# A change to a kernel

A Trainium2 kernel in Tile. Each change is traced through the code before it is run; then its result is given, and at the end why.

## The inputs

From the reference program:

~~~python
D_MODEL = 1024
BATCH = 1
SEQ = 512
DEPTH = 1
PLE_DIM = 256
D_MIX = D_MODEL
D_SSM = D_MIX // 2
SSM_GROUP = 16
N_SSM_GROUPS = D_SSM // SSM_GROUP
SSM_STATE = 64
D_SGU = D_MIX - D_SSM
SGU_CHUNK = 128
N_SGU_HEADS = 4
SGU_HEAD_DIM = D_SGU // N_SGU_HEADS
D_IN = D_SSM + 2 * D_SGU
PEER_HEADS = 8
PEER_NKEYS = 128
PEER_NEXPERTS = PEER_NKEYS * PEER_NKEYS
PEER_TOPK = 16
PEER_HALF = 128
PEER_QDIM = 2 * PEER_HALF
PEER_BLOCK = 128
EPS = 1e-6
_first_inputs = first_inputs
_narrow_inputs = first_inputs
DEPTH_2 = 2
N_META = 16
GRID_W = 64
BLOCK = 128
FRONT_PAD = BLOCK - N_META
D_FF = 4 * D_MODEL
A_HEADS = 4
A_DK = 128
A_DV = 128
A_CHUNK = 64
A_CONV = 5
A_QKW = A_HEADS * A_DK
A_VW = A_HEADS * A_DV
B_HEADS = 8
B_KV = 2
B_HD = 64
B_WIN = 128
B_QW = B_HEADS * B_HD
B_KVW = B_KV * B_HD
C_HEADS = 8
C_KV = 2
C_HD = 128
C_QW = C_HEADS * C_HD
C_KVW = C_KV * C_HD
ROPE_THETA = 10000.0
MIX_AB = A_VW + B_QW
IN_AB = sum(AB_SIZES)
IN_C = C_QW + 2 * C_KVW
def setup_inputs(seed=0):
    out = dict(first_inputs(seed))
    for name, value in second_inputs(seed + 1).items():
        if name != "x":
            out[name + "_2"] = value
    return out
def setup_inputs(seed=0):
    import zlib
    import numpy as np
    out = dict(_drawn_inputs(seed))
    spreads = {}
    factors = {'s5_a_re': 4.34,
     'attn_norm_g_2': 3.61,
     'a_out_norm_g_2': 7.008,
     'b_q_norm_g_2': 8.0,
     'b_k_norm_g_2': 8.0,
     'b_sink_2': 8.0,
     'c_q_norm_g_2': 8.0,
     'c_k_norm_g_2': 8.0}
    for name, (base, spread) in spreads.items():
        noise = np.random.default_rng([zlib.crc32(name.encode()), seed]).standard_normal(out[name].shape)
        drawn = base * np.exp(spread * noise) if base else spread * noise
        out[name] = __import__('jax').numpy.asarray(drawn.astype(out[name].dtype))
    for name, factor in factors.items():
        out[name] = (out[name] * factor).astype(out[name].dtype)
    return out
~~~

## The kernel

This version passes the check below. Parts that the changes do not touch are left out, as marked.

~~~python
# ... lines 1 to 4 stand in the diff
import concourse.tile as tile
from concourse import mybir
from concourse.bass_utils import run_bass_kernel_spmd
F32 = mybir.dt.float32
F32R = mybir.dt.float32r
I32 = mybir.dt.int32
U32 = mybir.dt.uint32
AF = mybir.ActivationFunctionType
ALU = mybir.AluOpType
AX = mybir.AxisListType
PSUM = bass.MemoryType.PSUM
# ... lines 16 to 23 left out
T5 = [(0, 0, 16)] + [(i + 1, 16 + 128 * i, 128) for i in range(4)]
# ... lines 25 to 49 left out
def _constants():
# ... lines 51 to 60 left out
        same = (r[:, None] // 32) == (r[None, :] // 32)
# ... lines 62 to 78 left out
    row = np.concatenate([meta, np.repeat(np.arange(8), 64)]).astype(f)
# ... lines 80 to 83 left out
    for n, v in enumerate((np.cos(ang).astype(f), np.sin(ang).astype(f))):
# ... lines 85 to 88 left out
def _pack(i):
# ... lines 90 to 112 left out
    a["vecs"] = _c(np.concatenate([_cols(v) for _, v in ch], axis=1))
# ... lines 114 to 129 left out
    row = [("a_log", i["a_log_2"]), ("dt_bias", i["dt_bias_2"]), ("sink", i["b_sink_2"][0])]
    a["rows"] = _c(np.concatenate([_rows(v) for _, v in row], axis=1))
# ... lines 132 to 149 left out
class Ctx:
    def tokens(self, total):
        self.T = total
        self.nb, self.hn = (1, 512) if total <= 512 else (2, total // 2)
        self.tiles = T4 if total == 512 else T5
    def pool(self, name, side):
        return self.tc.tile_pool(name=name, bufs=1, side=side, reuse_waits="tile")
    def enter(self, name, side):
        cm = self.pool(name, {"left": "right", "right": "left"}[side] if self.turned else side)
        p = cm.__enter__()
        self.opened[name] = cm, p
        return p
    def leave(self, *names):
        for n in names:
            self.opened.pop(n)[0].__exit__(None, None, None)
# ... lines 165 to 173 stand in the diff
        with self.pool("raw%d" % n, "right") as pool:
            self.raw = lambda dtype=F32: pool.tile([128, 1024], dtype, name="w_raw", bufs=n)
            yield
    @contextmanager
    def work(self):
        with self.tc.tile_pool(name="small", bufs=2, side="right", reuse_waits="tile") as self.small:
            with self.pool("norm", "right") as self.norms:
                yield
    def norm(self, name, bufs=1):
        return self.norms.tile([128, 528], F32, name=name, bufs=bufs)[:, :self.T]
# ... lines 184 to 201 stand in the diff
        nc.vector.scalar_tensor_tensor(y, a, 1.5, y, op0=ALU.add, op1=ALU.mult)
    return y
def exp_exact(c, out, x, n):
    nc, sp = c.nc, c.small
    xc = sp.tile([128, n], F32, name="ex_x", bufs=1)
    nc.vector.tensor_scalar(xc, x, 88.0, -87.0, op0=ALU.min, op1=ALU.max)
    ki = sp.tile([128, n], I32, name="ex_i", bufs=1)
    nc.vector.tensor_scalar(ki, xc, 1.4426950408889634, None, op0=ALU.mult)
    kf = sp.tile([128, n], F32, name="ex_k", bufs=1)
# ... lines 211 to 213 left out
    p = sp.tile([128, n], F32, name="ex_p", bufs=1)
# ... lines 215 to 218 left out
    ef = sp.tile([128, n], I32, name="ex_e", bufs=1)
    nc.vector.tensor_scalar(ef, kf, 127.0, 8388608.0, op0=ALU.add, op1=ALU.mult)
    nc.vector.tensor_tensor(out, p, ef.bitcast(F32), ALU.mult)
def split(c, src, hi, lo, scale=None):
    nc = c.nc
    if scale is None:
        nc.scalar.activation(hi, src, AF.Copy)
        nc.vector.tensor_tensor(lo, src, hi.bitcast(F32), ALU.subtract)
    else:
        nc.scalar.activation(hi, src, AF.Copy, scale=scale)
        nc.vector.scalar_tensor_tensor(lo, src, scale, hi.bitcast(F32), op0=ALU.mult, op1=ALU.subtract)
def weights(c, src, nk, n):
# ... lines 231 to 233 left out
    hi = c.wp.tile([128, 1024], F32R, name="w_hi", bufs=2)[:, :nk * n]
    lo = c.wp.tile([128, 1024], F32R, name="w_lo", bufs=2)[:, :nk * n]
    split(c, raw, hi, lo)
    return [t.rearrange("p (k n) -> p k n", k=nk) for t in (hi, lo)]
def product(c, ps, parts, first=True, last=True, n=None, late=1):
# ... lines 239 to 241 left out
    for i, (st, mv, a, b) in enumerate(order):
# ... lines 243 to 245 left out
def token_stats(c, acc, width):
    nc, n = c.nc, len(c.tiles)
    ps = c.aux()
    for j, t0, sz in c.tiles:
        nc.tensor.matmul(ps[:sz, j:j + 1], lhsT=acc[:, t0:t0 + sz], rhs=c.ones[:, 0:1], start=True, stop=True)
    v = c.small.tile([128, n], F32, name="ts_v")
    sz = c.tiles[0][2]
# ... lines 253 to 258 left out
    return newton_rsqrt(c, v, n)
def along_tokens(c, col):
    nc = c.nc
    dg = c.norm("sq", 2)
    ps = [c.aux() for _ in range(c.nb)]
    for j, t0, sz in c.tiles:
        nc.vector.tensor_scalar(dg[:sz, t0:t0 + sz], c.ident[:sz, :sz], col[:sz, j:j + 1], None, op0=ALU.mult)
        at = t0
# ... lines 267 to 285 left out
    ps = along_tokens(c, col)
    row = c.norm(name)
# ... lines 288 to 293 left out
        self.row, self.held, self.hold = None, [], hold
# ... lines 295 to 302 left out
def pair_split(c, pool, name, bufs=1, chunks=8):
    t = pool.tile([128, 2, chunks, c.T], F32R, name=name, bufs=bufs)
    return t[:, 0], t[:, 1]
class S5:
# ... lines 307 to 316 left out
    def transition(self):
# ... lines 318 to 336 left out
        ki = tmp.tile([128, 128], I32, name="ki")
# ... lines 338 to 355 left out
        nr, den, t0, t1 = sm("nr"), sm("den"), sm("t0"), sm("t1")
# ... lines 357 to 416 left out
        same = self.outer.tile([128, 32], F32, name="same")
# ... lines 418 to 434 left out
        ps = c.aux().rearrange("p (r i m) -> p r i m", r=4, i=4)
# ... lines 436 to 443 left out
def s5_states(c, pool, xs, S, hf):
# ... lines 445 to 453 left out
    for s, ere, eim in quarters:
        ps = [c.aux().rearrange("p (a n) -> p a n", a=4) for _ in range(2)]
# ... lines 456 to 483 left out
        ps = c.aux().rearrange("p (a n) -> p a n", a=4)
# ... lines 485 to 500 left out
def mix_layer(c):
    nc, d = c.nc, c.d
    tt = nc.vector.tensor_tensor
    with c.pool("mix", "right") as pool:
# ... lines 505 to 507 left out
        with c.pool("s5", "right") as s5p:
# ... lines 509 to 511 left out
            with c.pool("s5t", "right") as tmp:
# ... lines 513 to 526 left out
                for m in range(4):
                    ps = c.mm()
# ... lines 529 to 546 left out
                banks = [c.mm()[:, 0] for _ in range(4)]
                for what, step in [(o[0], int(o[1])) for o in V_ORDER]:
                    if what == "v":
                        for t in range(4):
                            s = slice(128 * t, 128 * t + 128)
                            for k2 in range(2):
                                k = 2 * step + k2
                                for n, (a, b) in enumerate(PASSES):
                                    nc.tensor.matmul(banks[t], lhsT=xg[b][:, k, s], rhs=w[a][:, k2],
# ... lines 556 to 567 left out
                for t in range(4):
                    for hd in range(4):
                        nc.scalar.activation(vn[:, hd, t], banks[t][:, 128 * hd:128 * hd + 128], AF.Gelu, scale=col[:, t:t + 1],
                                             accum_out=mean[:, 4 * hd + t:4 * hd + t + 1])
            sp, u, states = c.enter("s5s", "right"), [], []
            for what, step in [(o[0], int(o[1])) for o in U_ORDER]:
                if what == "u":
                    ps = c.mm()
# ... lines 576 to 583 left out
                elif what == "s":
                    states.append(s5_states(c, sp, xs, S, step))
# ... lines 586 to 593 left out
            hi = pool.tile([128, 4, 512], F32R, name="vn")
            um = []
            for k in range(4):
                square_sum(c, acc, k, u[k])
                um.append((hi[:, k], pool.tile([128, 512], F32R, name="u", bufs=5)))
                split(c, u[k], *um[k], scale=c.vec("g_sgu", k))
            row, _ = token_rows(c, acc, 512, "row")
            c.h = [h.tile([128, 528], F32, name="h", bufs=9)[:, 16:] for h in [c.enter("h", "left")] for _ in range(8)]
            held = {}
            def half(m, k0, pair):
# ... lines 604 to 607 left out
                ps = c.mm()
# ... lines 609 to 616 left out
            for what, step in [(o[0], int(o[1])) for o in OUT_ORDER]:
                if what == "p":
                    first_half(step)
                elif what == "s":
                    states.append(s5_states(c, sp, xs, S, step))
                else:
                    s5_outputs(c, sp, xs, S, step, states[step], ys)
            c.leave("s5s", "s5o")
        with c.pool("glu", "right") as gp:
# ... lines 626 to 631 left out
            for un in range(2):
                w = weights(c, d["w_glu"][un], 4, 256)
                for m2 in range(2):
                    m = 2 * un + m2
                    s = slice(128 * m2, 128 * m2 + 128)
                    ps = c.mm()
# ... lines 638 to 657 left out
def sgu_norm(c, vn, mean):
# ... lines 659 to 666 left out
    r = newton_rsqrt(c, var, 16)
# ... lines 668 to 677 left out
    ps = c.aux()
    nc.tensor.matmul(ps, lhsT=c.ones, rhs=wb[:, 0].rearrange("p h t -> p (h t)"), start=True, stop=True)
# ... lines 680 to 686 left out
        ps = c.aux()
# ... lines 688 to 695 left out
DENSE = 384
BLOCK = 32
# ... lines 698 to 710 left out
def peer(c, acc, hn):
    nc, d = c.nc, c.d
    tt = nc.vector.tensor_tensor
    n, blocks = DENSE, DENSE // BLOCK
    with c.pool_d("peer_d") as dram, c.pool("gel", "left") as gelp:
        rows = Own(c, gelp)
        w_q = [weights(c, d["wq"][k], 8, 128) for k in range(2)]
        low = [c.raw(F32R) for _ in range(4)]
        high = [rows.rows(F32R) for _ in range(4)]
# ... lines 720 to 724 left out
        for k in range(2):
            w = w_q[k]
            ps = c.mm()
# ... lines 728 to 738 left out
        g_all = dram.tile([128, blocks, 128, BLOCK], F32, name="g_all")
        first = [s + 8 for s in range(120) if (s + 1) * EARLY // 120 > s * EARLY // 120]
        early = {}
        def reach(a):
            w = weights(c, d["U"][a], 8, 128)
            ps = c.mm()
# ... lines 745 to 748 left out
        def ahead(k):
            for _ in range(min(k, len(first) - len(early))):
# ... lines 751 to 754 left out
        with c.pool("sel", "right") as sel:
            at = sel.tile([128, n], F32, name="at")
# ... lines 757 to 766 left out
            with c.pool("stage", "right") as sp:
                scatter_gates(c, sp, at, bt, gt, g_all, beside)
        ahead(128)
        with c.pool("ga", "right") as gp:
# ... lines 771 to 773 left out
            def prepare(s, ga):
# ... lines 775 to 779 left out
                if s % 4 == 0:
                    gates[0] = gp.tile([128, blocks, 4, BLOCK], F32, name="g", bufs=2)
                    nc.sync.dma_start(gates[0], g_all[:, :, s:s + 4])
                f = gp.tile([128, n], F32, name="f", bufs=FS)
                by = lambda t: t.rearrange("p (b t) -> p b t", b=blocks)
# ... lines 785 to 795 left out
            held = [c.aux()[:, None, :] for _ in range(HELD)]
# ... lines 797 to 799 left out
            for g in range(16):
                if g < 15:
                    nxt = pair()
                for m in range(8):
# ... lines 804 to 810 left out
                    ps = held[m] if keep else c.mm()
# ... lines 812 to 827 left out
class Own:
    def __init__(self, c, pool):
        self.c, self.done, self.ready, self.chosen = c, 0, 0, 0
# ... lines 831 to 834 left out
        self.ids = pool.tile([128, 128], I32, name="own_ids")
# ... lines 836 to 844 left out
    def choose(self, e16):
        nc, s = self.c.nc, slice(self.chosen, self.chosen + 32)
        nc.vector.tensor_copy(self.ids[:, s], e16.rearrange("p h s -> p (h s)"))
        self.ready, self.chosen = self.chosen, self.chosen + 32
    def use(self, i, r, at=None):
        nc = self.c.nc
        stt = nc.vector.scalar_tensor_tensor
        one = slice(i % 128, i % 128 + 1)
# ... lines 853 to 865 left out
    def go(self, k, place):
        nc, i0 = self.c.nc, self.done
        k = min(k, (256 if self.ready == 128 else self.ready) - i0)
# ... lines 869 to 873 left out
        ids = held[:, :k].bitcast(I32)
# ... lines 875 to 883 left out
    def add(self):
# ... lines 885 to 887 left out
        for q in range(2):
            ps = c.mm()[:, 0]
# ... lines 890 to 895 left out
def retrieve(c, tk, hk, rows, go, ahead, first):
# ... lines 897 to 910 left out
    def keys_of(h, s16, i16):
# ... lines 912 to 914 left out
        for k in range(2):
# ... lines 916 to 919 left out
            ps = c.mm()
# ... lines 921 to 934 left out
    def pairs_of(h2, s16, i16):
        both = slice(h2, h2 + 2)
# ... lines 937 to 953 left out
        for t in (3, 0, 1, 2):
# ... lines 955 to 964 left out
            nc.vector.tensor_reduce(e_all[:, t, both].rearrange("p h s -> p (h s)"), hit, axis=AX.X, op=ALU.add)
            ahead(1)
            go(GO_T)
        rows.choose(e_all[:, 3, both])
    new = lambda: (tk.tile([128, 4, 2, 2, 16], F32, name="s16", bufs=2), tk.tile([128, 4, 2, 2, 16], U32, name="i16", bufs=2))
    before = None
    for h2 in range(0, 10, 2):
        now = new()
        if h2 < 8:
            keys_of(h2, *now)
            ahead(2)
        if before:
            pairs_of(h2 - 2, *before)
            go(GO_H)
        if h2 < 8:
            keys_of(h2 + 1, *now)
            ahead(2)
            go(GO_H)
        before = now
# ... lines 984 to 991 left out
    rows.ready = 128
    nc.scalar.activation(rows.gate, g_one[:, 3].rearrange("p h s -> p (h s)"), AF.Copy)
    return e_all, g_one
def by_slot(c, tk, e16, gate, s, at, bt, gt):
    nc = c.nc
    ps = c.aux()
# ... lines 998 to 1000 left out
    ei = tk.tile([128, 128], I32, name="ei", bufs=2)
    e2 = tk.tile([128, 2, 128], I32, name="e2", bufs=2)
# ... lines 1003 to 1007 left out
def scatter_gates(c, sp, at, bt, gt, g_all, beside):
    nc = c.nc
    iota = sp.tile([128, 128], F32, name="iota")
    nc.sync.dma_start(iota, c.d["c_iota"])
    each = iota[:, None, :].to_broadcast([128, 4, 128])
    for blk in range(DENSE // BLOCK):
        stage = sp.tile([128, 128, BLOCK], F32, name="stage", bufs=2)
        for f in range(0, BLOCK, 4):
            t = BLOCK * blk + f
            ps = c.aux()
            hot = sp.tile([128, 2, 4, 128], F32, name="hot", bufs=HOTS)
            for k, v in enumerate((bt, at)):
# ... lines 1020 to 1031 left out
def per_layer(c, acc, hg):
# ... lines 1033 to 1035 left out
    hi = held.tile([128, 8, 528], F32R, name="xhi")
    lo = []
    old = c.dram.tile([128, 8, 528], F32, name="h_old")
    with c.pool("ple", "right") as pool:
        px = pool.tile([128, 2, 512], F32, name="px")
        nc.sync.dma_start(px, d["pT"])
        pp = pair_split(c, pool, "pp", chunks=2)
        for k in range(2):
            split(c, px[:, k], pp[0][:, k], pp[1][:, k])
        proj = pool.tile([128, 8, 512], F32, name="proj")
        def projections(un):
            w = weights(c, d["w_proj"][un], 2, 512)
            for m4 in range(4):
                s = slice(128 * m4, 128 * m4 + 128)
                ps = c.mm()
                product(c, ps, [((w[0][:, k, s], w[1][:, k, s]), (pp[0][:, k], pp[1][:, k])) for k in range(2)])
                nc.scalar.activation(proj[:, 4 * un + m4], ps[:, 0], AF.Copy)
        def gates(m):
            w = weights(c, d["w_gate"][m], 8, 128)
            ps = c.mm()
            product(c, ps, [((w[0][:, k], w[1][:, k]), (hg[0][:, k], hg[1][:, k])) for k in range(8)])
            return ps
        ps = gates(0)
        for un in range(2):
            projections(un)
        row, _ = token_rows(c, acc, 1024, "row")
        sums = c.norm("acc"), held.tile([128, 528], F32, name="acc2")
# ... lines 1063 to 1068 left out
        both = pool.tile([128, 8], F32, name="both")
        tt(both, c.vecs("g_fin"), c.vecs("g_fin"), ALU.mult)
        nc.vector.tensor_scalar(both, both, EPS, None, op0=ALU.add)
        tt(both, both, newton_rsqrt(c, both, 8), ALU.mult)
# ... lines 1073 to 1075 left out
        nc.scalar.activation(hi[:, :, :16], meta[:, 2], AF.Copy)
        for m in range(8):
# ... lines 1078 to 1086 left out
            if m == 7:
                nc.scalar.activation(hi[:, m, 16:], h, AF.Copy, scale=gain[:, m:m + 1])
            square_sum(c, sums[1][:, 16:], m, h, eng=nc.vector if m == 7 else None, scale=both[:, m:m + 1])
# ... lines 1090 to 1093 left out
            if m < 7:
                nc.scalar.activation(hi[:, m, 16:], h, AF.Copy, scale=gain[:, m:m + 1])
            lo.append(c.opened["h"][1].tile([128, 528], F32R, name="h", bufs=9))
            tt(lo[m][:, :16], meta[:, 2, m], hi[:, m, :16].bitcast(F32), ALU.subtract)
            nc.vector.scalar_tensor_tensor(lo[m][:, 16:], h, gain[:, m:m + 1], hi[:, m, 16:].bitcast(F32), op0=ALU.mult,
                                           op1=ALU.subtract)
    return sums, old, [(hi[:, k], lo[k]) for k in range(8)]
# ... lines 1101 to 1108 left out
class Delta:
    pass
def delta_inputs(c, keep, pool, xk, rows):
    nc, d = c.nc, c.d
    tt, ts, stt = nc.vector.tensor_tensor, nc.vector.tensor_scalar, nc.vector.scalar_tensor_tensor
    T = c.T
    D = Delta()
# ... lines 1116 to 1126 left out
    vt = D.vt = keep.tile([128, 5, 4, 128], F32, name="vt")
    kv = pool.tile([128, 2, 4, T], F32, name="kv")
# ... lines 1129 to 1133 left out
    def small_heads():
        ps = c.mm()
        product(c, ps[:16], [((wbh[:, 0, k], wbh[:, 1, k]), xk[k]) for k in range(8)])
        rows.use(lambda row: tt(c.sv(ba), ps[:16, :, :c.hn], c.sv(row[:16]), ALU.mult))
    def convolve(m, raw):
        y = qT[:, m] if m < 4 else kv[:, m // 4 - 1, m % 4]
# ... lines 1140 to 1151 left out
    def decays():
        bat = pool.tile([128, 5, 16], F32, name="bat")
        nc.vector.memset(bat[:, 0], 0.0)
        ps = c.aux()
        for j, t0, sz in T5:
# ... lines 1157 to 1163 left out
        sx, sa, se, sq, sp = sm("sx"), sm("sa"), sm("se"), sm("sq"), sm("sp")
# ... lines 1165 to 1169 left out
        ts(sp, se, 2.0, None, op0=ALU.add)
        nc.vector.reciprocal(sp, sp)
        tt(se, se, sp, ALU.mult)
        tt(sq, se, se, ALU.mult)
        ts(sp, sq, 2.0 / 15, 2.0 / 13, op0=ALU.mult, op1=ALU.add)
        for n in (11, 9, 7, 5, 3, 1):
            tt(sp, sp, sq, ALU.mult)
            ts(sp, sp, 2.0 / n, None, op0=ALU.add)
        tt(sp, sp, se, ALU.mult)
        stt(sp, sx, 0.0, sp, op0=ALU.max, op1=ALU.add)
        gg = D.gg = keep.tile([128, 5, 8], F32, name="gg")
        stt(gg, sp.rearrange("p (j n) -> p j n", j=5), -1.0, ex[:, None, :].to_broadcast([128, 5, 8]), op0=ALU.mult, op1=ALU.mult)
# ... lines 1182 to 1193 left out
        ps = c.aux()
# ... lines 1195 to 1206 left out
    def query_norms():
        sums = keep.tile([128, 5, 4], F32, name="q_ss")
        nc.vector.memset(sums[:, 0], 1.0)
        ps = c.aux()
        for h in range(4):
            sqr = c.norm("sq", 2)
            nc.scalar.activation(sqr, qT[:, h], AF.Square)
            for j, t0, sz in T5:
# ... lines 1215 to 1218 left out
        r = newton_rsqrt(c, sums.rearrange("p j h -> p (j h)"), 20)
        ts(sums.rearrange("p j h -> p (j h)"), r, 0.5 * 128 ** -0.5, None, op0=ALU.mult)
        D.rq = sums
    def turn(j):
        _, t0, sz = T5[j]
        cols = slice(t0, t0 + sz)
        ps = c.aux()
        for h in range(4):
            nc.tensor.transpose(ps[:sz, 128 * h:128 * h + 128], kv[:, 0, h, cols], c.ident)
        sqr = D.kn[j] = keep.tile([128, 4, 128], F32, name="kn%d" % j)
        nc.scalar.activation(sqr[:sz], heads(ps[:sz]), AF.Copy)
        ss = c.small.tile([128, 8], F32, name="gd_ss")[:, :4]
        if sz < 128:
            nc.vector.memset(ss, 1.0)
        for h in range(4):
            dump = pool.tile([128, 128], F32, name="dump", bufs=2)
            nc.scalar.activation(dump[:sz], ps[:sz, 128 * h:128 * h + 128], AF.Square, accum_out=ss[:sz, h:h + 1])
        ts(ss[:sz], ss[:sz], 0.25, EPS, op0=ALU.mult, op1=ALU.add)
        r = newton_rsqrt(c, ss, 4)
        ts(r, r, 0.5, None, op0=ALU.mult)
        tt(sqr[:sz], sqr[:sz], r[:sz][:, :, None].to_broadcast([sz, 4, 128]), ALU.mult)
    def values(j):
        _, t0, sz = T5[j]
        ps = c.aux()
        for h in range(4):
            nc.tensor.transpose(ps[:sz, 128 * h:128 * h + 128], kv[:, 1, h, t0:t0 + sz], c.ident)
        nc.scalar.activation(vt[:sz, j], heads(ps[:sz]), AF.Copy, scale=0.5)
    def back(j):
        _, t0, sz = T5[j]
        ps = c.aux()
# ... lines 1249 to 1263 left out
    keys, both, rows_of = ([pool.tile([n] + shape, F32, name="%s%d" % (name, n)) for n, _ in groups]
                           for name, shape in (("bk", [16, 16]), ("bm", [2, 16, 16]), ("br", [4, 16])))
    def key_blocks(j):
        _, t0, sz = T5[j]
        ps = c.aux()
# ... lines 1269 to 1283 left out
    def block_rows():
# ... lines 1285 to 1288 left out
        ps = c.aux()
        nc.tensor.transpose(ps[:80, :128], st.rearrange("p v j h -> p (v j h)"), c.ident)
        turned = pool.tile([80, 128], F32, name="st_t")
        nc.scalar.activation(turned, ps[:80, :128], AF.Copy)
        nc.sync.dma_start(row_d.rearrange("v q t -> (v q) t"), turned)
        nc.sync.dma_start(rows_of[0], row_d[:, 4:].rearrange("v q (b i) -> (q b) v i", b=8))
        nc.sync.dma_start(rows_of[1], row_d[:, 0:4, 0:16].rearrange("v q i -> q v i"))
    def block_inverses():
        D.inv = [keep.tile([128, 32, 16], F32, name="inv"), keep.tile([16, 8, 16], F32, name="inv0")]
        work = []
        for (n, out), key, m, r in zip(groups, keys, both, rows_of):
# ... lines 1300 to 1313 left out
        for k in range(15):
            new = [(x[:, :, :k + 1, k + 1:], t[:, :, :k + 1, k + 1:], [n, 2, k + 1, 15 - k]) for n, m, x, t in work]
            for (n, m, x, t), (_, y, shape) in zip(work, new):
                tt(y, x[:, :, :k + 1, k:k + 1].to_broadcast(shape), m[:, :, k:k + 1, k + 1:].to_broadcast(shape), ALU.mult)
            for v, y, _ in new:
                tt(v, v, y, ALU.subtract)
        for (n, m, x, t), (_, out) in zip(work, groups):
# ... lines 1321 to 1331 left out
    before = None
# ... lines 1333 to 1335 left out
    for n, m in enumerate(order):
# ... lines 1337 to 1339 left out
        ps = c.mm()
        product(c, ps, [((w[0][:, k], w[1][:, k]), xk[k]) for k in range(8)], late=1 if n else 2)
        raw = raws[n % 3]
        rows.use(lambda row, raw=raw, ps=ps: tt(c.sv(raw[:, 2:T + 2]), c.pv(ps), c.sv(row), ALU.mult))
        if before:
            convolve(*before)
        if n == 2:
            small_heads()
        before = m, raw
        for f in beside[n]:
            f()
    convolve(*before)
    return D, beside[12:]
def delta_rule(c, pool, D, zg, beside):
# ... lines 1354 to 1356 left out
    qT, kT, vt, osum = D.qT, D.kT, D.vt, D.osum
    lev, blk, past = D.lev, D.blk, D.past
    state = [None, None]
    hv = lambda ps, sz: ps[:sz].rearrange("p (h w) -> p h w", h=4)[:, :, :sz]
    new = lambda n: pool.tile([128, 4, 128], F32, name=n, bufs=2 if n in ("d", "uk") else 4)
    def turned(src, dst, sz):
        ps = c.aux()
        for h in range(4):
            nc.tensor.transpose(ps[:sz, 128 * h:128 * h + sz], src[:sz, h, :sz], c.ident[:sz, :sz])
        nc.scalar.activation(dst[:sz, :, :sz], hv(ps, sz), AF.Copy)
# ... lines 1367 to 1373 stand in the diff
        nc.sync.dma_start(dT[:sz, :, :sz], bass.AP(tensor=rows.tensor, offset=rows.offset, ap=[[0, sz], [128, 4], [1, sz]]))
        kk = D.kk_d[j, :sz, :4 * sz].rearrange("i (h c) -> i h c", h=4)
        nc.sync.dma_start(u[:sz, :, :sz], kk)
        for h in range(4):
            stt(dT[:sz, h, :sz], dT[:sz, h, :sz], gc[:sz, j, g0 + h:g0 + h + 1], past[:sz, a, :sz], op0=ALU.subtract, op1=ALU.add)
        nc.scalar.activation(dT[:sz, :, :sz], dT[:sz, :, :sz], AF.Exp)
        for h in range(4):
            stt(u[:sz, h, :sz], u[:sz, h, :sz], beta[:sz, j, g0 + h:g0 + h + 1], dT[:sz, h, :sz], op0=ALU.mult, op1=ALU.mult)
        ut = new("ut")
        turned(u, ut, sz)
        ps = c.aux()
        for h in range(4):
            nc.tensor.matmul(ps[:sz, 128 * h:128 * h + sz], lhsT=kT[:, h, cols], rhs=qT[:, h, cols], start=True, stop=True)
        qk = new("qk")
        tt(qk[:sz, :, :sz], hv(ps, sz), dT[:sz, :, :sz], ALU.mult)
        return qk, u, ut
    def inverse(a, j, made):
# ... lines 1391 to 1397 stand in the diff
        tt(v((f, e)[a]).rearrange("p h (b c) -> p h b c", c=16), small[:, :, None, :].to_broadcast([sz, 4, sz // 16, 16]),
           blk[:sz, None, :sz // 16, None].to_broadcast([sz, 4, sz // 16, 16]), ALU.mult)
# ... lines 1400 to 1434 stand in the diff
        qk, f = made
        c.lane = "step"
        g0 = 4 * a
        s = state[a]
        if s is None:
            r = vt[:, j]
        else:
# ... lines 1442 to 1445 left out
            for h in range(4):
                stt(r[:sz, h], ps[:sz, 128 * h:128 * h + 128], neg[:sz, j, g0 + h:g0 + h + 1], vt[:sz, j, h],
                    op0=ALU.mult, op1=ALU.add)
        ps = c.aux()
# ... lines 1450 to 1455 left out
        if not last:
            kde = pool.tile([128, 4, 128], F32, name="kde")
            tt(kde[:sz], D.kn[j][:sz], kd[:sz, j, g0:g0 + 4][:, :, None].to_broadcast([sz, 4, 128]), ALU.mult)
            ps = c.aux()
            for h in range(4):
                nc.tensor.matmul(ps[:, 128 * h:128 * h + 128], lhsT=kde[:sz, h], rhs=vn[:sz, h], start=True, stop=True)
            ns = pool.tile([128, 4, 128], F32, name="s%d" % a, bufs=2)
            if s is None:
                nc.scalar.activation(ns, ps.rearrange("p (h w) -> p h w", h=4), AF.Copy)
# ... lines 1465 to 1471 stand in the diff
        o = ps[:sz].rearrange("p (h w) -> p h w", h=4)
        if (a == 0) == (j <= 2):
            nc.scalar.activation(osum[:sz, j], o, AF.Copy)
        else:
            tt(osum[:sz, j], o, osum[:sz, j], ALU.add)
        if s is not None:
            ps = c.aux()
            for h in range(4):
                nc.tensor.matmul(ps[:sz, 128 * h:128 * h + 128], lhsT=qT[:, h, cols], rhs=s[:, h], start=True, stop=True)
            for h in range(4):
                stt(osum[:sz, j, h], ps[:sz, 128 * h:128 * h + 128], eg[:sz, j, g0 + h:g0 + h + 1], osum[:sz, j, h],
                    op0=ALU.mult, op1=ALU.add)
        if not last:
# ... lines 1485 to 1499 stand in the diff
def delta_finish(c, pool, D, zg, j):
    nc, osum = c.nc, D.osum
    tt, ts = nc.vector.tensor_tensor, nc.vector.tensor_scalar
    _, t0, sz = T5[j]
    sqr = pool.tile([128, 4, 128], F32, name="er")
    nc.scalar.activation(sqr[:sz], osum[:sz, j], AF.Square)
    ss = c.small.tile([128, 8], F32, name="gd_ss")
    if sz < 128:
        nc.vector.memset(ss, 1.0)
    nc.vector.tensor_reduce(ss[:sz, 0:4], sqr[:sz], axis=AX.X, op=ALU.add)
    for _ in range(2):
        tt(ss[:sz, 0:4], ss[:sz, 0:4], D.rq[:sz, j], ALU.mult)
    ts(ss[:sz, 0:4], ss[:sz, 0:4], 1.0 / 128, EPS, op0=ALU.mult, op1=ALU.add)
    r = newton_rsqrt(c, ss[:, 0:4], 4)
    tt(r[:sz], r[:sz], D.rq[:sz, j], ALU.mult)
    tt(osum[:sz, j], osum[:sz, j], r[:sz][:, :, None].to_broadcast([sz, 4, 128]), ALU.mult)
    ps = c.aux()
# ... lines 1517 to 1520 left out
def window_inputs(c, pool, qb, kb, vb):
    nc, d = c.nc, c.d
    tt, ts, stt = nc.vector.tensor_tensor, nc.vector.tensor_scalar, nc.vector.scalar_tensor_tensor
    T = c.T
# ... lines 1525 to 1528 left out
    sink = sink[:, 16:24]
    dist = pool.tile([128, 400], F32, name="dist")
    nc.sync.dma_start(dist, d["c_dist"])
    dist0 = pool.tile([128, 144], F32, name="dist0")
    nc.sync.dma_start(dist0, d["c_dist0"])
    dist1 = pool.tile([128, 272], F32, name="dist1")
# ... lines 1535 to 1541 stand in the diff
        for m in range(4):
            nc.tensor.transpose(ps[:sz, 128 * m:128 * m + 128], qb[:, m, cols], c.ident)
        nc.tensor.transpose(pk[:sz, 0:128], kb[:, cols], c.ident)
        nc.tensor.transpose(pk[:sz, 128:256], vb[:, cols], c.ident)
        nc.scalar.activation(vt[:sz, j], pk[:sz, 128:256], AF.Copy)
        q3 = ps[:sz].rearrange("p (h w) -> p h w", h=8)
        k3 = pk[:sz, 0:128].rearrange("p (h w) -> p h w", h=2)
        sq = pool.tile([128, 10, 64], F32, name="wsq", bufs=2)
        nc.scalar.activation(sq[:sz, 0:8], q3, AF.Square)
        nc.scalar.activation(sq[:sz, 8:10], k3, AF.Square)
        ss = c.small.tile([128, 10], F32, name="wa_ss")
        if sz < 128:
# ... lines 1554 to 1560 stand in the diff
        ps, pk = c.aux(), c.aux()
        flat = sq.rearrange("p h w -> p (h w)")
        for m in range(4):
            nc.tensor.transpose(ps[:, 128 * m:128 * m + sz], flat[:sz, 128 * m:128 * m + 128], c.ident[:sz, :sz])
        nc.tensor.transpose(pk[:, 0:sz], flat[:sz, 512:640], c.ident[:sz, :sz])
# ... lines 1566 to 1582 stand in the diff
            ps = c.aux()
            lt = qb[r, m, t0:t0 + sz]
            if lo == 1:
                nc.tensor.matmul(ps[:sz, 0:nk], lhsT=lt, rhs=kb[r, 0:nk], start=True, stop=True)
            else:
                nc.tensor.matmul(ps[:sz, 0:16], lhsT=lt, rhs=kb[r, 0:16], start=True, stop=True)
                k0 = 16 + 128 * (lo - 1)
                nc.tensor.matmul(ps[:sz, 16:nk], lhsT=lt, rhs=kb[r, k0:k0 + nk - 16], start=True, stop=True)
            stt(p[m], pen, -float(2.0 ** -(4 * kv + m + 1)), ps[:sz, :nk], op0=ALU.mult, op1=ALU.add)
        sk = sink[:sz, 4 * kv:4 * kv + 4]
# ... lines 1593 to 1598 left out
        nc.scalar.activation(es[:sz], es[:sz], AF.Exp)
        ts(mx[:sz], mx[:sz], -1.0, None, op0=ALU.mult)
        den = c.small.tile([128, 4], F32, name="wa_d")
        for m in range(4):
            nc.scalar.activation(p[m], p[m], AF.Exp, bias=mx[:sz, m:m + 1],
                                 accum_out=den[:sz, m:m + 1])
        tt(den[:sz], den[:sz], es[:sz], ALU.add)
# ... lines 1606 to 1611 stand in the diff
            ps = c.aux()
            for m in range(4):
                nc.tensor.transpose(ps[:n, 128 * m:128 * m + sz], p[m][:, o:o + n], c.ident[:sz, :sz])
            pT = turned()
            nc.scalar.activation(pT[:n, :, :sz], ps[:n].rearrange("p (m w) -> p m w", m=4)[:, :, :sz], AF.Copy)
            nc.tensor.matmul(out, lhsT=vt[:n, b, r], rhs=pT[:n, :, :sz], start=i == 0, stop=i == len(blocks) - 1)
# ... lines 1618 to 1623 stand in the diff
    def rsqrt(acc, tiles, eps):
        ps = c.aux()
        v = c.small.tile([128, 5], F32, name="nr_v")
        nc.vector.memset(v[:, 0:1], 1.0)
        for j, t0, sz in tiles:
            nc.tensor.matmul(ps[:sz, j:j + 1], lhsT=acc[:, t0:t0 + sz], rhs=c.ones[:, 0:1], start=True, stop=True)
        if len(tiles) == 5:
            ts(v[:16, 0:1], ps[:16, 0:1], 1.0 / 1024, EPS, op0=ALU.mult, op1=ALU.add)
        ts(v[:, 1:], ps[:, 1:5], 1.0 / 1024, eps, op0=ALU.mult, op1=ALU.add)
        return newton_rsqrt(c, v, 5)
    row = c.norm("row")
    for acc, tiles, eps, to in ((sums[1], T5, EPS * EPS, row), (sums[0], [(j + 1, t0, sz) for j, t0, sz in T4], EPS, keep)):
        for h, ps in enumerate(along_tokens(c, rsqrt(acc, tiles, eps))):
            nc.scalar.activation(to[:, h * c.hn:(h + 1) * c.hn], ps[:, :c.hn], AF.Copy)
    return row
def ab_layer(c, sums, old, xk):
    nc, d = c.nc, c.d
    tt = nc.vector.tensor_tensor
    with c.psum(3, 2):
        c.turned = True
# ... lines 1644 to 1646 left out
        qb = wp.tile([128, 4, c.T], F32, name="qb")
        kb = wp.tile([128, c.T], F32, name="kb")
# ... lines 1649 to 1653 left out
        for n, m in enumerate(order):
# ... lines 1655 to 1657 left out
            ps = c.mm()
            product(c, ps, [((w[0][:, k], w[1][:, k]), xk[k]) for k in range(8)])
            dst = zg[:, m - 12] if m < 16 else qb[:, m - 16] if m < 20 else (kb, vb)[m - 20]
            rows.use(lambda row: tt(c.sv(dst), c.pv(ps), c.sv(row), ALU.mult))
            if m < 16:
                th = gp.tile([128, c.T], F32, name="th", bufs=2)
                nc.scalar.activation(th, dst, AF.Tanh, scale=0.5)
                nc.vector.scalar_tensor_tensor(dst, th, 1.0, dst, op0=ALU.add, op1=ALU.mult)
                nc.vector.tensor_scalar(dst, dst, c.vec("g_aout"), 0.5, op0=ALU.mult, op1=ALU.mult)
# ... lines 1667 to 1673 stand in the diff
        vt, consts, norms = window_inputs(c, wa, qb, kb, vb)
        args = (qb, kb, vt, consts, yb)
        def beside(n):
# ... lines 1677 to 1682 stand in the diff
            before = c.norm("sq", 2)
            nc.sync.dma_start(before, old[:, m])
            tt(before, before, first, ALU.mult)
            nc.sync.dma_start(old[:, m], before)
# ... lines 1687 to 1693 stand in the diff
    for k in range(4):
        split(c, zg[:, k], ya[0][:, k], ya[1][:, k])
    c.leave("gdk", "wqkv")
    h = c.enter("h", "left").tile([128, 8, c.T], F32, name="h")
    c.h = [h[:, k] for k in range(8)]
    y = [(yb[0][:, k], yb[1][:, k]) for k in range(4)] + [(ya[0][:, k], ya[1][:, k]) for k in range(4)]
    with c.psum(3, 2):
        for m in range(8):
            w = weights(c, d["w_oab"][m], 8, 128)
            before = c.norm("sq", 2)
            nc.sync.dma_start(before, old[:, m])
            ps = c.mm()
            product(c, ps, [((w[0][:, (k + 4) % 8], w[1][:, (k + 4) % 8]), y[k]) for k in range(8)])
            tt(c.sv(c.h[m]), c.pv(ps), c.sv(before), ALU.add)
    c.leave("ya", "wa", "yb")
def dense_layer(c):
# ... lines 1710 to 1712 left out
    T = c.T
# ... lines 1714 to 1718 left out
    vt = pool.tile([128, 2, 5, 256], F32R, name="vt")
# ... lines 1720 to 1735 left out
    def transposed(tile, src, x, ss):
        _, t0, sz = tile
        nh = src.shape[1]
        ps = c.aux()
# ... lines 1740 to 1742 left out
        for h in range(nh):
            dump = pool.tile([128, 128], F32, name="dump", bufs=2)
            nc.scalar.activation(dump[:sz], ps[:sz, 128 * h:128 * h + 128], AF.Square, accum_out=ss[:sz, h:h + 1])
    def rotated(j, tile, x, dst, a):
        _, t0, sz = tile
# ... lines 1748 to 1758 left out
        ps = c.aux()
# ... lines 1760 to 1762 left out
    def inverse_rms(ss, n, scale, name):
        ts(ss, ss, 1.0 / 128, EPS, op0=ALU.mult, op1=ALU.add)
        r = newton_rsqrt(c, ss, n)
# ... lines 1766 to 1768 left out
    with c.psum(2, 2):
        xk, rows = norm_split(c, c.enter("xc", "left"), "xg", "g_attn", 8, 1)
        def project(m, w):
            ps = c.mm()
# ... lines 1773 to 1779 left out
        def turn_k(j):
            transposed(T5[j], kT, kx[:T5[j][2], j], sk[:, 2 * j:2 * j + 2])
# ... lines 1782 to 1784 left out
        def turn_v(j):
            _, t0, sz = T5[j]
# ... lines 1787 to 1789 left out
            split(c, ps[:sz, :256], vt[:sz, 0, j], vt[:sz, 1, j])
        turned = {}
        def front_q(j, kv):
            turned[j] = pool.tile([128, 4, 128], F32, name="rx", bufs=3)
            transposed(T4[j], qT[:, 4 * kv:4 * kv + 4], turned[j], sq[kv][:, 4 * j:4 * j + 4])
        def turn_q(j, kv):
            rotated(j + 1, T4[j], turned.pop(j), qT[:, 4 * kv:4 * kv + 4], 0)
        rq = [None, None]
        def norm_q(kv):
            rq[kv] = inverse_rms(sq[kv], 16, 128 ** -0.5, "rq%d" % kv)
        order = (1, 2, 3, 4, 0)
        some = lambda f, js, *a: [lambda j=j: f(j, *a) for j in js]
        turn = lambda j: rotated(j, T5[j], kx[:T5[j][2], j], kT, 1)
# ... lines 1803 to 1807 left out
        for n, m in enumerate(steps[:8]):
            w, ahead = ahead, load(n + 1)
            for k, f in enumerate(beside.get(m, ())):
                c.lane = ("aux", "aux_b")[k % 2]
# ... lines 1812 to 1816 left out
    def attend(j, kv):
        _, t0, sz = T4[j]
# ... lines 1819 to 1821 left out
        r = rq[kv][:sz, 4 * j:4 * j + 4]
        for h in range(4):
            ps = c.ps.tile([128, 2, 512], F32, name="score", bufs=2)
            for b in range(nb):
                nc.tensor.matmul(ps[:sz, b, :hn], lhsT=qT[:, 4 * kv + h, t0:t0 + sz],
                                 rhs=kT[:, kv, b * hn:(b + 1) * hn], start=True, stop=True)
# ... lines 1828 to 1836 left out
        for b, k0, n in T5:
# ... lines 1838 to 1842 left out
            for i, (x, y) in enumerate(PASSES):
                nc.tensor.matmul(po, lhsT=vt[:n, x, b, 128 * kv:128 * kv + 128], rhs=pT[:n, y],
                                 start=b == 0 and i == 0, stop=b == 4 and i == 2)
        hi, lo = (yc[s][:, 4 * kv:4 * kv + 4, t0:t0 + sz] for s in range(2))
        nc.scalar.activation(hi, out, AF.Copy)
        tt(lo, out, hi.bitcast(F32), ALU.subtract)
    def out_half(m, half):
        w = weights(c, d["w_oc"][m][:, 512 * half:512 * half + 512], 4, 128)
        ps = c.mm()
# ... lines 1852 to 1859 left out
    with c.psum(1, 2):
        do = lambda f, *a: (f, a)
        front0, front1, turn0, turn1 = ([do(f, j, kv) for j in range(4)] for f in (front_q, turn_q) for kv in range(2))
        heads0, heads1 = ([do(attend, j, kv) for j in range(4)] for kv in range(2))
# ... lines 1864 to 1869 left out
    with c.psum(6, 2):
# ... lines 1871 to 1873 left out
def ff_layer(c, layer, out=None):
    nc, d = c.nc, c.d
    tt = nc.vector.tensor_tensor
    with c.pool("xf", "right") as xp, c.pool("hid", "left") as hp, c.psum(6 // c.nb, 2):
        xk, rows = norm_split(c, xp, "xg", "g_mlp", 8 * layer, 2)
        for half in range(2):
            hid = pair_split(c, hp, "hid", chunks=16)
            for m in range(16):
                w = weights(c, d["w_f1_%d" % layer][16 * half + m], 8, 128)
                ps = c.mm()
# ... lines 1884 to 1891 left out
            for m in range(8):
                ps = c.mm()
# ... lines 1894 to 1907 left out
def fused_blocks(tc, d, out):
# ... lines 1909 to 1911 left out
    with ExitStack() as st:
        cp = st.enter_context(tc.tile_pool(name="consts", bufs=1))
        c.wp = st.enter_context(tc.tile_pool(name="weights", bufs=2))
# ... lines 1915 to 1923 left out
        c.turned = False
        with c.work():
            c.tokens(512)
            with c.psum(4, 4):
# ... lines 1928 to 1949 left out
~~~

## The check

Each version is built for the chip and then run in the instruction-level simulator with its race detector on. The run must end, and the outputs must be finite and agree with the reference within bounds. A version can fail by a data race, a semaphore race, a deadlock, NaN or inf, wrong values, a read of memory that it has not written, or a refusal by the build. The simulator fills memory that was never written with NaN and refuses most reads of bytes that still belong to an earlier tile. Tile gives a tile its slot at its first write; tiles of one tag take their slots in the order in which the code first writes them, while other ready work may be reordered; a deadlock over slots is found when the kernel is built.

## Change 1, to the kernel above

~~~diff
--- before.py
+++ after.py
@@ -1,4 +1,5 @@
 from contextlib import ExitStack, contextmanager
+from itertools import zip_longest
 import numpy as np
 import concourse.bacc as bacc
 import concourse.bass as bass
@@ -165,9 +166,9 @@
     def pool_d(self, name):
         return self.tc.tile_pool(name=name, bufs=1, space=DRAM)
     @contextmanager
-    def psum(self, mm, aux):
+    def psum(self, mm, aux, **banks):
         with self.tc.tile_pool(name="psum", bufs=1, space=PSUM, reuse_waits="tile") as self.ps:
-            self.nmm, self.naux, self.lane = mm, aux, "aux"
+            self.nmm, self.naux, self.lane, self.banks = mm, aux, "aux", banks
             yield
     @contextmanager
     def raw_units(self, n):
@@ -184,18 +185,18 @@
     def mm(self):
         return self.ps.tile([128, self.nb, 512], F32, name="mm", bufs=self.nmm)
     def aux(self):
-        return self.ps.tile([128, 512], F32, name=self.lane, bufs=self.naux)
+        return self.ps.tile([128, 512], F32, name=self.lane, bufs=self.banks.get(self.lane, self.naux))
     def pv(self, ps):
         return ps[:, :, :self.hn]
     def sv(self, t):
         return t.rearrange("p (b n) -> p b n", b=self.nb)
-def newton_rsqrt(c, v, n):
+def newton_rsqrt(c, v, n, name="rs"):
     nc, sp = c.nc, c.small
-    ii = sp.tile([128, n], I32, name="rs_i", bufs=1)
+    ii = sp.tile([128, n], I32, name=name + "_i", bufs=1)
     nc.vector.tensor_scalar(ii, v.bitcast(I32), 1, None, op0=ALU.logical_shift_right)
-    y = sp.tile([128, n], F32, name="rs_y")
+    y = sp.tile([128, n], F32, name=name + "_y")
     nc.vector.tensor_scalar(y.bitcast(I32), ii, -1.0, float(0x5F3759DF), op0=ALU.mult, op1=ALU.add)
-    a = sp.tile([128, n], F32, name="rs_a", bufs=1)
+    a = sp.tile([128, n], F32, name=name + "_a", bufs=1)
     for _ in range(3):
         nc.vector.scalar_tensor_tensor(a, y, -0.5, v, op0=ALU.mult, op1=ALU.mult)
         nc.vector.tensor_tensor(a, a, y, ALU.mult)
@@ -1367,7 +1368,7 @@
     def front(a, j):
         _, t0, sz = T5[j]
         cols = slice(t0, t0 + sz)
-        c.lane = "front"
+        c.lane = "prep"
         g0 = 4 * a
         dT, u = new("d"), new("f")
         rows = D.row_d[a, 4 * j:4 * j + 4]
@@ -1391,7 +1392,6 @@
         _, t0, sz = T5[j]
         qk, f, ut = made
         small = D.inv[0][:, 16 * a + 4 * j - 4:16 * a + 4 * j] if j else D.inv[1][:, 4 * a:4 * a + 4]
-        c.lane = "prep%d" % a
         v = lambda t: t[:sz, :, :sz]
         e = pool.tile([128, 4, 128], F32, name="e%d" % a)
         mid = lambda n: pool.tile([128, 256], F32, name=n, bufs=3)
@@ -1400,35 +1400,46 @@
         if a == 1:
             turned(e, f, sz)
         if sz < 128:
-            return qk, f
+            return
         uk = new("uk")
         tt(uk, ut, lev[:, 1 - a][:, None, :].to_broadcast([128, 4, 128]), ALU.mult)
         if a == 0:
             turned(f, e, sz)
+        yield
         half = f.rearrange("p h (b two w) -> p h b two w", two=2, w=16)[:, :, :, 1 - a]
         px, xh = (t[:, :256].rearrange("p (h w) -> p h w", h=4) for t in (c.aux(), mid("x")))
         for h in range(4):
             nc.tensor.matmul(px[:, h], lhsT=uk[:, h], rhs=half[:, h], start=True, stop=True)
         nc.scalar.activation(xh, px, AF.Copy)
+        yield
         ps = c.aux()[:, :256].rearrange("p (h w) -> p h w", h=4)
         for h in range(4):
             nc.tensor.matmul(ps[:, h], lhsT=e[:, h], rhs=xh[:, h], start=True, stop=True)
         tt(half, half, ps.rearrange("p h (b w) -> p h b w", w=16), ALU.subtract)
+        yield
         for n in (32, 64):
             mine, other = ([slice(2 * n * b + n * o, 2 * n * b + n * o + n) for b in range(64 // n)] for o in (a, 1 - a))
             heads = lambda t, r: t[r, :4 * n].rearrange("p (h w) -> p h w", h=4)
-            pe, px, ps, et, xt = c.aux(), c.aux(), c.aux(), mid("t"), mid("x")
+            both, et, xt = c.aux(), mid("t"), mid("x")
+            pe, px = both[:, :256], both[:, 256:]
             for own, far in zip(mine, other):
                 for h in range(4):
                     nc.tensor.matmul(heads(px, own)[:, h], lhsT=ut[far, h, own], rhs=f[far, h, far], start=True, stop=True)
                     nc.tensor.matmul(heads(pe, own)[:, h], lhsT=f[own, h, own], rhs=c.ident[own, own], start=True, stop=True)
                 nc.scalar.activation(xt[own, :4 * n], px[own, :4 * n], AF.Copy)
                 nc.scalar.activation(et[own, :4 * n], pe[own, :4 * n], AF.Copy)
+            yield
+            ps = c.aux()
             for own, far in zip(mine, other):
                 for h in range(4):
                     nc.tensor.matmul(heads(ps, own)[:, h], lhsT=heads(et, own)[:, h], rhs=heads(xt, own)[:, h], start=True, stop=True)
                 tt(f[own, :, far], f[own, :, far], heads(ps, own), ALU.subtract)
-        return qk, f
+            yield
+    def inverses(n, made):
+        c.lane = "prep"
+        for _ in zip_longest(*(inverse(*chunk(n, a), made[a]) for a in range(2))):
+            pass
+        return [m[:2] for m in made]
     def step(a, j, made):
         _, t0, sz = T5[j]
         cols = slice(t0, t0 + sz)
@@ -1465,7 +1476,7 @@
             else:
                 for h in range(4):
                     stt(ns[:, h], s[:, h], el[:, j, g0 + h:g0 + h + 1], ps[:, 128 * h:128 * h + 128], op0=ALU.mult, op1=ALU.add)
-        c.lane = "front"
+        c.lane = "out"
         ps = c.aux()
         for h in range(4):
             nc.tensor.matmul(ps[:sz, 128 * h:128 * h + 128], lhsT=qk[:sz, h, :sz], rhs=vn[:sz, h], start=True, stop=True)
@@ -1485,15 +1496,15 @@
             state[a] = ns
     chunk = lambda n, a: (a, n if a == 0 else 4 - n)
     made = [[front(*chunk(n, a)) for a in range(2)] for n in range(2)]
-    ready = [inverse(*chunk(0, a), made[0][a]) for a in range(2)]
+    ready = inverses(0, made[0])
     for n in range(5):
         for a in range(2):
             step(*chunk(n, a), ready[a])
         if n < 4:
-            ready = [inverse(*chunk(n + 1, a), made[1][a]) for a in range(2)]
+            ready = inverses(n + 1, made[1])
         if n < 3:
             made = [made[1], [front(*chunk(n + 2, a)) for a in range(2)]]
-        c.lane = "front"
+        c.lane = "out"
         beside(n)
         for j in ((), (), (2,), (1, 3), (0, 4))[n]:
             delta_finish(c, pool, D, zg, j)
@@ -1535,7 +1546,7 @@
     nc.sync.dma_start(dist1, d["c_dist1"])
     vt = pool.tile([128, 5, 128], F32, name="wvt")
     def norms(j):
-        c.lane = "front"
+        c.lane = "win"
         _, t0, sz = T5[j]
         cols = slice(t0, t0 + sz)
         ps, pk = c.aux(), c.aux()
@@ -1554,7 +1565,7 @@
             nc.vector.memset(ss, 1.0)
         nc.vector.tensor_reduce(ss[:sz], sq[:sz], axis=AX.X, op=ALU.add)
         ts(ss[:sz], ss[:sz], 1.0 / 64, EPS, op0=ALU.mult, op1=ALU.add)
-        r = newton_rsqrt(c, ss, 10)
+        r = newton_rsqrt(c, ss, 10, "wa")
         ts(r[:, 0:8], r[:, 0:8], 0.125, None, op0=ALU.mult)
         tt(sq[:sz, 0:8], q3, r[:sz, 0:8][:, :, None].to_broadcast([sz, 8, 64]), ALU.mult)
         tt(sq[:sz, 8:10], k3, r[:sz, 8:10][:, :, None].to_broadcast([sz, 2, 64]), ALU.mult)
@@ -1566,17 +1577,15 @@
         nc.scalar.activation(qb[:, :, cols], ps.rearrange("p (m w) -> p m w", m=4)[:, :, :sz], AF.Copy, scale=gain[:, 0:1])
         nc.scalar.activation(kb[:, cols], pk[:, 0:sz], AF.Copy, scale=gain[:, 1:2])
     return vt, (sink, dist, dist0, dist1), norms
-def window_attention(c, qb, kb, vt, consts, yb, tasks, lanes, scores, turned):
+def window_attention(c, qb, kb, vt, consts, yb, tasks, scores, turned):
     sink, dist, dist0, dist1 = consts
-    nc, d = c.nc, c.d
+    nc = c.nc
     tt, ts, stt = nc.vector.tensor_tensor, nc.vector.tensor_scalar, nc.vector.scalar_tensor_tensor
-    for n, (j, kv) in enumerate(tasks):
+    def weights_of(j, kv):
         _, t0, sz = T5[j]
-        c.lane = lanes[n % len(lanes)]
         lo, hi = (1, 1) if j == 0 else (max(1, j - 1), min(4, j + 1))
         nk = 16 + 128 * (hi - lo + 1)
         pen = (dist0, dist1, dist, dist, dist)[j][:sz, :nk]
-        blocks = [(0, 0, 16)] + [(b, 16 + 128 * (b - lo), 128) for b in range(lo, hi + 1)]
         r = slice(64 * kv, 64 * kv + 64)
         p = [t[:sz, :nk] for t in scores()]
         for m in range(4):
@@ -1606,6 +1615,9 @@
         nc.vector.reciprocal(den[:sz], den[:sz])
         for m in range(4):
             ts(p[m], p[m], den[:sz, m:m + 1], None, op0=ALU.mult)
+        return j, r, p, [(0, 0, 16)] + [(b, 16 + 128 * (b - lo), 128) for b in range(lo, hi + 1)]
+    def values_of(j, r, p, blocks):
+        _, t0, sz = T5[j]
         po = c.aux()
         out = po[r].rearrange("p (m w) -> p m w", m=4)[:, :, :sz]
         for i, (b, o, n) in enumerate(blocks):
@@ -1618,6 +1630,13 @@
         hi_, lo_ = (yb[s][r, :, t0:t0 + sz] for s in range(2))
         nc.scalar.activation(hi_, out, AF.Copy)
         tt(lo_, out, hi_.bitcast(F32), ALU.subtract)
+    before = None
+    for task in tasks:
+        now = weights_of(*task)
+        if before:
+            values_of(*before)
+        before = now
+    values_of(*before)
 def norm_rows(c, sums, keep):
     nc = c.nc
     ts = nc.vector.tensor_scalar
@@ -1667,7 +1686,7 @@
             for f in beside[n] if n < len(beside) else ():
                 f()
         c.leave("gd1", "xab", "h")
-    with c.psum(0, 2):
+    with c.psum(0, 2, prep=3, out=1):
         yb = pair_split(c, c.enter("yb", "right"), "yb", chunks=4)
         wa = c.enter("wa", "right")
         g = c.enter("gd2", "right")
@@ -1677,6 +1696,7 @@
             if n == 0:
                 D.query_norms()
         delta_rule(c, g, D, zg, beside)
+        c.lane = "win"
         for j in range(5):
             norms(j)
         for m in range(8):
@@ -1687,7 +1707,7 @@
         def scores():
             two = [c.wp.tile([128, 1024], F32R, name=n, bufs=2).bitcast(F32) for n in ("w_hi", "w_lo")]
             return [t[:, 512 * k:512 * k + 400] for t in two for k in range(2)]
-        window_attention(c, *args, [(j, kv) for j in range(5) for kv in range(2)], ("prep0", "prep1", "front"), scores,
+        window_attention(c, *args, [(j, kv) for j in range(5) for kv in range(2)], scores,
                          lambda: g.tile([128, 4, 128], F32, name="wpT", bufs=2))
         c.leave("gd2")
     ya = pair_split(c, c.enter("ya", "right"), "ya", chunks=4)
~~~

### Trace

1. Hunks in order.
- `zip_longest` import.
- `psum(**banks)`: slot count per lane.
- `aux()` takes bufs from `banks`; `newton_rsqrt` gains a tag prefix.
- `front`: lane "front" becomes "prep".
- `inverse`: its lane line is removed.
- `inverse` becomes a generator; `pe` and `px` share one tile `both`; `inverses` interleaves a=0 and a=1.
- `step`: output lane "out".
- Loop calls `inverses`; `beside` and `delta_finish` use lane "out".
- `norms`: lane "win", tags wa_i, wa_y, wa_a.
- `window_attention` split into `weights_of` and `values_of`, pipelined by one task, all on one lane.
- `c.psum(0, 2, prep=3, out=1)`; `c.lane = "win"`; `lanes` argument dropped.

2. Banks. Before: front 2, prep0 2, prep1 2, step 2 = 8. After: prep 3, step 2, out 1, win 2 = 8. An "aux" tag would add two more, but `front` sets "prep" before its first `c.aux()`. The start of `window_inputs` is partly left out. Each tile is [128, 512] fp32, 2 KiB, one bank. The count fits.

3. Return value. The old `inverse` returned `qk, f` with `qk, f, ut = made`, and f was updated in place. `front` returns `qk, u, ut`, so `m[:2]` gives the same two tiles. For j=0 the generator returns at its first `next`, after the writes of f, and `zip_longest` runs the other one to the end. The values are unchanged.

4. Shared bank `both`: does it break the matmul results? Every matmul has `start=True, stop=True`. The Trainium skill, "PSUM — Partial Sum Buffer", states that a first matmul clears the written bits of the bank and leaves the data. Nothing accumulates here, so px (columns 256 to 256+4n) and pe (columns 0 to 4n) survive each other. For n=64, 4n=256 fills each half exactly. The copies read only `[own, :4 * n]`, which four heads have written.

5. Shared bank `both`: do row tiles collide? The px matmul reads operand partitions `far`, and the pe matmul reads `own`.
- n=32, a=0: mine = [0:32, 64:96], other = [32:64, 96:128].
- First pair, h=0: `heads(px, own)` has lhsT `ut[32:64, h, 0:32]`, which is row tile 32, and writes partitions 0:32.
- The next instruction `heads(pe, own)` has lhsT `f[0:32, h, 0:32]`, which is row tile 0, and also writes partitions 0:32.
- n=64, a=1: px uses rows 0:64, pe uses rows 64:128, and both write partitions 64:128.

These are back-to-back TensorE instructions. The same skill page states that different row tiles cannot access one bank at the same time, that software must synchronise them, and that two such writes of one tiling mode into one bank and quadrant raise the collision error at 4 or more fp32 columns per matmul. In the old code pe and px were separate live tiles and so in separate banks. Each held one row tile per quadrant: in px, own 0:32 and own 64:96 differ in quadrant. Now both sit in one bank and one quadrant. The two matmuls write disjoint columns and neither reads the other's output, so there is no data dependence. Tile gives two TensorE instructions on one bank queue order only, and no line in the diff adds a wait. Eight alternating writes per pair collide on every schedule. This first occurs in `inverses(0, ...)` for a=1, j=4, n=32: own 32:64, far 0:32.

6. Prep slots. Interleaved allocation order: turned0, turned1, px0, px1, ps0, ps1, both0, both1, ps0, ps1, the last four again for n=64. Each tile is read by its copy or subtract before the generator's `yield`, so the tile three back is released by instructions written earlier. No cycle forms.

7. `mid` tags, bufs=3. Tag "x" in order: xh0, xh1, xt0(32), xt1(32), xt0(64), xt1(64). xt1(32) takes the slot of xh0, whose reader is the earlier `ps` matmul. xt0(64) takes that of xh1, also read earlier. At most two are live. Tag "t" is the same with et. Tag "uk" has bufs=2, and uk0 and uk1 are both read in the next stage. `e0` and `e1` have separate tags. All slots free in order.

8. Lane "out", one slot.
- `step` takes `ps`, and `o` is read by the copy or add into `osum`. Only then is the second `c.aux()` written.
- The next `step` has lines 1442 to 1455 under `c.lane = "step"`.
- `query_norms` holds one `ps`. Its inner lines are left out, and no second `aux` is printed.
- `delta_finish` takes one.

No two tiles of this lane are live in the printed lines.

9. Pipelined scores. `scores()` takes one w_hi and one w_lo, each bufs=2. The order is weights_of(0), weights_of(1), values_of(0), weights_of(2). Task 2 takes task 0's slots, which the transposes of values_of(0) release, and these are written earlier. The last task is drained by the final `values_of`. The small tiles mx, es and den are consumed inside `weights_of`. Two slots suffice.

10. Lane "win", two slots.
- `norms` takes `ps, pk`, then a second pair. The readers of q3 and k3 (the Square activations and the two `tt`) precede the second pair's transposes, which depend on `sq` anyway.
- `weights_of`: each `ps` is read by its `stt` at once.
- `values_of`: `po` is allocated first but written only after the first `ps`. Order of first writes is ps(block 0), po, ps(block 1), and so on. Block 1 needs block 0's slot, which the copy into `pT` frees, while po keeps the other. The old code also held po and ps in one two-slot lane, and slots come from the free pool.
- `po` accumulates with `start=i == 0` in its own live bank, so no other start clears its bits.
- `along_tokens` is not called here in the printed lines.

This lane does not deadlock.

11. New small tags: wa_i 40 bytes, wa_y 2 × 40, wa_a 40 per partition before padding. The total SBUF cannot be formed from the printed lines, and the growth is well under 1 KiB. Each tile is written before it is read inside `newton_rsqrt`.

12. Weighing. Bank count, slot order and values close in steps 2 to 4 and 6 to 11. Step 5 stays open: matmuls from row tiles `far` and `own` write the same bank and quadrants of `both` with only queue order between them, on every schedule. The forecast is a PSUM bank conflict reported as a data race in the first `inverses` call. The uncertainty is whether the detector or builder treats row tiles this way, with a pass or a build refusal as the alternatives.

Verdict before the run: it fails with a data race (chance of passing: 30 in 100).

### Result

The version failed with a data race.

~~~text
PsumBankConflict: PSUM bank conflict (core 0): PE WRITE(prep_18541) and the earlier PE WRITE(prep_18541) both use PSUM bank 1, partitions 32-63, and nothing orders them: the earlier instruction is PE instruction #9258 and engine PE is only synchronized with PE instructions through #9257. PSUM collision: two Tensor Engine matmuls from different row tiles (stationary operands at SBUF partitions 0 and 32, tiling mode 32x32) write the same PSUM bank quadrant (partitions 32-63 and 32-63) without ordering. The PE array runs different row tiles of one tiling mode concurrently; on trn2 this is NRT error 1004 (PSUM_COLLISION) at 4 or more fp32 columns per matmul and silently wrong sums at 1-2 columns.
Prior Instruction I-18544 :  PE Matmult wait:S[DVE_49]>=2884 out=[dt.float32@prep_18541_set+16640:[[512, 32], [1, 32]]] in=[dt.float32@f_18436_set:[[512, 32], [1, 32]], dt.float32@ut_18448_set+32:[[512, 32], [1, 32]]] start_tensor_calc=True stop_tensor_calc=True tile_size=(32, 32) tile_position=(0, 32) 
Current Instruction I-18545 :  PE Matmult out=[dt.float32@prep_18541_set+16384:[[512, 32], [1, 32]]] in=[dt.float32@ident_61_set+4128:[[128, 32], [1, 32]], dt.float32@f_18436_set+16416:[[512, 32], [1, 32]]] start_tensor_calc=True stop_tensor_calc=True tile_size=(32, 32) tile_position=(32, 32) 
~~~

## Trying a fix

Step 5 of the trace found it. PE instruction #9258, I-18544, is the `px` matmul, rows 0, offset 16640 = 32 × 512 + 256. I-18545 is `pe`, rows 32, offset 16384. Both use `both`, bank 1, partitions 32-63. They need separate live tiles.

~~~diff
--- before.py
+++ after.py
@@ -1421,6 +1421,5 @@
             mine, other = ([slice(2 * n * b + n * o, 2 * n * b + n * o + n) for b in range(64 // n)] for o in (a, 1 - a))
             heads = lambda t, r: t[r, :4 * n].rearrange("p (h w) -> p h w", h=4)
-            both, et, xt = c.aux(), mid("t"), mid("x")
-            pe, px = both[:, :256], both[:, 256:]
+            pe, px, et, xt = c.aux(), c.aux(), mid("t"), mid("x")
             for own, far in zip(mine, other):
                 for h in range(4):
~~~

Two live tiles cannot share a bank, and within each tile every quadrant receives one row tile. First writes on prep become px0, pe0, px1, pe1, ps0, ps1 over three slots. pe1 waits for copies of generator 0 that precede the `yield`, so no cycle forms. The bank total stays 8. The remaining risk is a later fault in the window or output lanes that this race hid; the slot counts there look sound. Chance of passing: 88 in 100.

The patched version passed the check.

The pass confirms that separate `pe` and `px` tiles remove the conflict and that three prep slots build; the patched version was not run on a chip. The patch cures the fault. It gives up the shared bank `both`, and with four such tiles over three slots `pe` of the second generator waits for a copy of the first. The interleaving and the window pipeline stay.

## Why change 1 failed

The deciding rule stands in the Trainium skill, "PSUM — Partial Sum Buffer": TensorE writes from different row tiles of one tiling mode into one bank and quadrant can collide unless software orders them, and the rule goes by bank and quadrant, not by column. Before the change the same two matmuls ran, but `pe` and `px` were separate live `c.aux()` tiles and so lay in different banks.

A chip would be harmed too: the page gives error 1004 from 4 fp32 columns per matmul, and these write 32 (not run).

The trace in hindsight. Step 5 decided it: its first case (a=1, n=32, own 32:64, far 0:32) fits the message; j=4 is likely, as the message does not name it.

Step 2 rested on the left-out start of `window_inputs`, and step 8 on the left-out lines of `query_norms` and of the end of `delta_finish`; step 11 could not form the SBUF total. The failing version was built before it was simulated, which settles its bank count, SBUF space and slot deadlock, and the patched version's build settles them with `pe` and `px` apart. Step 12's doubt is settled: the detector does check row tiles. The patched version's pass covers the values in steps 3 and 7 to 10 in the simulator; step 4's claim about values in the shared bank is not tested by it.

To carry over. When a change packs two matmul outputs into one PSUM tile, compare the start partitions of the stationary operands and the output quadrants of neighbouring matmuls. Writes from different row tiles of one tiling mode need separate banks, or at least separate quadrants, or an ordering between them stronger than queue order, even when their columns are disjoint.
